# Per-engine loop lengths: the TensorE loop extended over all 24 groups with padded trips, and the Q cast moved wholly to GpSimd

A Trainium2 kernel in Tile, reviewed for correctness before it was run.

## The reference

~~~python
import numpy as np
def setup_inputs():
    batch, heads, seq, dim = (8, 12, 1024, 64)
    return {'Q': np.random.randn(batch, heads, seq, dim).astype(np.float32), 'K': np.random.randn(batch, heads, seq, dim).astype(np.float32), 'V': np.random.randn(batch, heads, seq, dim).astype(np.float32), 'stride': 64}
def reference(Q: np.ndarray, K: np.ndarray, V: np.ndarray, stride: int) -> np.ndarray:
    batch, heads, seq, dim = Q.shape
    scale = 1.0 / np.sqrt(dim)
    result = np.zeros_like(V)
    for i in range(seq):
        attend_positions = np.arange(0, seq, stride)
        q = Q[:, :, i:i + 1, :].copy()
        k = K[:, :, attend_positions, :].copy()
        v = V[:, :, attend_positions, :].copy()
        scores = np.einsum('bhqd,bhkd->bhqk', q, k) * scale
        weights = np.exp(scores - np.max(scores, axis=-1, keepdims=True))
        weights = weights / (np.sum(weights, axis=-1, keepdims=True) + 1e-10)
        result[:, :, i, :] = np.einsum('bhqk,bhkd->bhqd', weights, v)[:, :, 0, :]
    return result.astype(np.float32)
import numpy as _np_drawn
_drawn = setup_inputs
def setup_inputs():
    _np_drawn.random.seed(228257001)
    return _drawn()
~~~

## The kernel before

This version passed the check below.

~~~python
import dataclasses
import math
from contextlib import ExitStack
import concourse.bass as bass
import concourse.tile as tile
from concourse import bass_utils, mybir
from concourse._compat import with_exitstack
FP32 = mybir.dt.float32
BF16 = mybir.dt.bfloat16
I16 = mybir.dt.int16
I32 = mybir.dt.int32
AF = mybir.ActivationFunctionType
ALU = mybir.AluOpType
def _ap_with(ap: bass.AP, new_ap, extra_offset: int = 0) -> bass.AP:
    return dataclasses.replace(
        ap, ap=[list(p) for p in new_ap], offset=ap.offset + extra_offset
    )
def _copy(nc, out: bass.AP, in_: bass.AP):
    sides = [
        mybir.BassSymbolicTensorAccessPattern(
            ap=side.ap, dtype=side.dtype, bass_ap=side,
            is_dma=True, for_custom_bir_dma=True,
        )
        for side in (in_, out)
    ]
    return nc.sync.add_instruction(
        mybir.InstDMACopy(
            name=nc.get_next_instruction_name(), engine=mybir.EngineType.SP,
            ins=sides[:1], outs=sides[1:], queue="qSPDynamicHW",
            mode="Copy",
        )
    )
class Program:
    ENGINES = ("PE", "DVE", "ACT", "POOL", "SP")
    LOOPS = ("PE", "DVE")
    def __init__(self, nc, tc, period, turns):
        self.nc, self.tc, self.ops = nc, tc, []
        self.period, self.turns = period, turns
        self.writer, self.readers = {}, {}
        self.steady = False
    def op(self, engine, fn, reads=(), writes=(), after=(), lane=None, gate=None, gates=(), turn=None, last=False):
        i = len(self.ops)
        deps, own = set(after), set()
        for k in reads:
            deps.add(self.writer.get(k))
            own.add(self.writer.get(k))
        for k in writes:
            deps.update(self.readers.get(k, ()))
            deps.add(self.writer.get(k))
            own.add(self.writer.get(k))
        deps.discard(None)
        for k in reads:
            self.readers.setdefault(k, []).append(i)
        for k in writes:
            self.writer[k], self.readers[k] = i, []
        steady = self.period * self.turns
        looped = engine in self.LOOPS and turn is not None and 0 <= turn < steady
        self.ops.append(dict(
            engine=engine, fn=fn, lane=lane or engine, deps=deps, own=own, turn=turn,
            gate=gate, gates=gates, last=last, looped=looped, first=not self.steady,
            later=engine in self.LOOPS and turn is not None and turn >= steady,
        ))
        return i
    def plan(self):
        known = {e: {} for e in self.ENGINES}
        before = {e: {} for e in self.ENGINES}
        signals = set()
        carriers = {}
        for i, o in enumerate(self.ops):
            if o["gate"]:
                carriers.setdefault(o["gate"], []).append(i)
        def learn(e, d):
            for k, v in self.ops[d]["done"].items():
                known[e][k] = max(known[e].get(k, -1), v)
        for i, o in enumerate(self.ops):
            e, waits, gate_waits = o["engine"], [], []
            for d in o["gates"]:
                assert d < i and self.ops[d]["gate"], (i, d)
                gate = self.ops[d]["gate"]
                gate_waits.append((gate, carriers[gate].index(d) + 1))
                learn(e, d)
            for d in sorted(o["deps"], reverse=True):
                p = self.ops[d]
                if p["lane"] == e and (e == "PE" or d not in o["own"]):
                    continue
                if known[e].get(p["lane"], -1) >= d:
                    continue
                assert not (o["looped"] or o["later"] or e == "PE"), ("needs more gates", i, e, d, p["lane"])
                while d is not None and self.ops[d]["gate"]:
                    later = (j for j in range(d + 1, i) if self.ops[j]["lane"] == p["lane"])
                    d = next(later, None)
                if d is None:
                    assert p["lane"] == e and o["first"], ("only a gate", i, e, p["gate"])
                    d = self.ops.index(p)
                    gate_waits.append((p["gate"], carriers[p["gate"]].index(d) + 1))
                else:
                    waits.append(d)
                learn(e, d)
            o["waits"], o["gates"] = waits, gate_waits
            signals.update(waits)
            done = dict(known[e])
            if o["lane"] == e:
                for k, v in before[e].items():
                    done[k] = max(done.get(k, -1), v)
                before[e] = done
            done[o["lane"]] = i
            o["done"] = done
        counts = {}
        for i, o in enumerate(self.ops):
            transfer = o["lane"] != o["engine"]
            o["step"] = 16 if transfer else int(i in signals or o["looped"] or o["later"] or o["last"])
            if o["gate"]:
                assert not transfer and i not in signals, (i, o)
                o["step"] = 0
            if o["step"]:
                counts[o["lane"]] = counts.get(o["lane"], 0) + o["step"]
            o["count"] = counts.get(o["lane"], 0)
        return counts, list(carriers)
    def emit(self):
        nc = self.nc
        engines = {
            "PE": nc.tensor, "DVE": nc.vector, "ACT": nc.scalar,
            "POOL": nc.gpsimd, "SP": nc.sync,
        }
        counts, names = self.plan()
        sems = {lane: nc.alloc_semaphore(f"at_{lane}") for lane in counts}
        gates = {name: nc.alloc_semaphore(f"gate_{name}") for name in names}
        taken = {}
        def put(o, back, *args):
            engine = engines[o["engine"]]
            for gate, n in o["gates"]:
                engine.wait_ge(gates[gate], n - back.get(gate, 0))
            for d in o["waits"]:
                p = self.ops[d]
                engine.wait_ge(sems[p["lane"]], p["count"])
            r = o["fn"](*args)
            if o["gate"]:
                r.then_inc(gates[o["gate"]], 1)
            elif o["step"]:
                r.then_inc(sems[o["lane"]], o["step"])
        with self.tc.tile_critical(no_gpsimd_drain=True):
            for e in ("ACT", "DVE", "POOL"):
                engines[e].addr_align(128, max_nops=0)
            for o in self.ops:
                if not (o["looped"] or o["later"]):
                    put(o, {})
            nc.sync.wait_ge(sems["ACT"], counts["ACT"])
            for e in self.LOOPS:
                mine = [o for o in self.ops if o["engine"] == e and o["looped"]]
                turns = [[o for o in mine if o["turn"] // self.period == t] for t in range(self.turns)]
                waited = [[n for o in turn for n in o["gates"]] for turn in turns]
                assert all(
                    [o["gate"] for o in turn] == [o["gate"] for o in turns[0]] and
                    [g for g, _ in w] == [g for g, _ in waited[0]]
                    for turn, w in zip(turns, waited)
                )
                back = {g: m - n for (g, n), (_, m) in zip(waited[0], waited[1])}
                assert all(
                    m - n == t * back[g]
                    for t, w in enumerate(waited) for (g, n), (_, m) in zip(waited[0], w)
                )
                with engines[e].Fori(0, self.turns) as turn:
                    for o in turns[0]:
                        put(o, {}, *([turn * self.period + o["turn"]] if e == "PE" else []))
                    for gate, n in back.items():
                        engines[e].sem_inc(gates[gate], -n)
                for gate, n in back.items():
                    assert gate not in taken
                    taken[gate] = n * self.turns
                for o in self.ops:
                    if o["engine"] == e and o["later"]:
                        put(o, taken, *([o["turn"]] if e == "PE" else []))
        stores = [(sems[lane], n) for lane, n in counts.items() if lane.startswith("out")]
        return stores, [*sems.values(), *gates.values()]
@with_exitstack
def kernel_body(
    ctx: ExitStack,
    tc: tile.TileContext,
    Q: bass.AP,
    K: bass.AP,
    V: bass.AP,
    stride: int,
    out: bass.AP,
):
    nc = tc.nc
    B, H, S, D = Q.shape
    NK = S // stride
    scale = 1.0 / math.sqrt(D)
    P = 128
    HG = 4
    NG = B * H // HG
    NC = NG // 2
    SD = S * D
    HK = HG * NK
    NT = 8
    PERIOD = 2
    assert B * H == NG * HG and S == 1024 and D == 64 and NK == 16 and NG % PERIOD == 0
    QBUFS = 10
    OBUFS = 8
    AHEAD = 4
    sb = ctx.enter_context(tc.tile_pool(name="sb", bufs=1))
    ps = ctx.enter_context(tc.tile_pool(name="ps", bufs=1, space=bass.MemoryType.PSUM))
    edge = sb.tile([P, 32], FP32, name="edge")
    k_raw = sb.tile([P, NC, D], FP32, name="k_raw")
    v_raw = sb.tile([P, NC, D], FP32, name="v_raw")
    k_bf = sb.tile([P, NC, D], BF16, name="k_bf")
    identity = sb.tile([P, P], BF16, name="identity")
    qn = [sb.tile([P, 32 * D], FP32, name=f"qn{i}") for i in range(QBUFS)]
    qb = [sb.tile([P, 32 * D], BF16, name=f"qb{i}") for i in range(2)]
    out_all = [sb.tile([P, 2, HG, NT, D], FP32, name=f"out_sb{i}") for i in range(OBUFS // 2)]
    out_sb = [out_all[i // 2][:, i % 2] for i in range(OBUFS)]
    qt = [sb.tile([P, 32 * D], BF16, name=f"qt{i}") for i in range(2)]
    low = [sb.tile([P, NT * HG, NK], FP32, name=f"low{i}") for i in range(2)]
    ex = [sb.tile([P, NT * HG, NK], FP32, name=f"ex{i}") for i in range(2)]
    wn = [sb.tile([P, NT * HG, NK], BF16, name=f"wn{i}") for i in range(2)]
    wt = [sb.tile([P, NT // 2, P], BF16, name=f"wt{i}") for i in range(2)]
    top = sb.tile([P, NT * HG], FP32, name="top")
    total = sb.tile([P, NT * HG], FP32, name="total")
    rec = [sb.tile([P, NT * HG], FP32, name=f"rec{i}") for i in range(2)]
    vm = [sb.tile([P, HG, D], BF16, name=f"vm{i}") for i in range(2)]
    k_t = sb.tile([P, NG, 2, HK], BF16, name="k_t")
    k_r = sb.tile([P, NC, D], BF16, name="k_r")
    v_bf = sb.tile([P, NC, D], BF16, name="v_bf")
    v_rep = sb.tile([P, NC, 2, D], BF16, name="v_rep")
    perm_v = sb.tile([P, 2, 2, HK], BF16, name="perm_v")
    spread = sb.tile([P, P], BF16, name="spread")
    s_sel = sb.tile([P, HG], BF16, name="s_sel")
    mask = sb.tile([P, HG, D], BF16, name="mask")
    sc_ps = [ps.tile([P, 512], FP32, name=f"sc{i}") for i in range(2)]
    wt_ps = [ps.tile([P, 512], FP32, name=f"wt_ps{i}") for i in range(2)]
    o_ps = ps.tile([P, 4, 512], FP32, name="o")
    prog = Program(nc, tc, PERIOD, (NG - 4) // PERIOD)
    op = prog.op
    stored = {}
    did = {}
    def load(g):
        n = 32
        op("SP", lambda: _copy(
            nc, qn[g % QBUFS],
            _ap_with(Q, [[HG * SD // n, n], [1, HG * SD // n]], g * HG * SD),
        ), writes=[f"qn{g % QBUFS}{h}" for h in range(2)], lane=f"q{g % QBUFS}")
    kv_src = [[stride * D, P], [2 * HG * SD, NC], [1, D]]
    def load_rows(name, tile_, src, lane):
        op("SP", lambda: nc.sync.dma_start(tile_, _ap_with(src, kv_src)),
           writes=[name], lane=lane)
    load_rows("k_raw", k_raw, K, f"out{OBUFS - 2}")
    load(0)
    load_rows("v_raw", v_raw, V, f"out{OBUFS - 1}")
    for g in range(1, QBUFS):
        load(g)
    op("POOL", lambda: nc.gpsimd.memset(identity, 0.0), writes=["identity"])
    op("POOL", lambda: nc.gpsimd.affine_select(
        out=identity, in_=identity, compare_op=ALU.not_equal, fill=1.0, base=0,
        pattern=[[-1, P]], channel_multiplier=1,
    ), reads=["identity"], writes=["identity"])
    for c in range(2):
        op("POOL", lambda c=c: nc.gpsimd.tensor_copy(
            out=perm_v[:, c],
            in_=identity[:, HK * c : HK * c + HK].unsqueeze(1).to_broadcast([P, 2, HK]),
        ), reads=["identity"], writes=[f"perm{c}"])
    op("POOL", lambda: nc.gpsimd.tensor_copy(
        out=spread.rearrange("p (q j) -> p q j", j=4),
        in_=identity.rearrange("p (j q) -> p q j", j=4),
    ), reads=["identity"], writes=["spread"])
    op("DVE", lambda: nc.vector.memset(k_t, 0.0),
       writes=[f"k_t{m}{c}{s}" for m in range(2) for c in range(2) for s in range(4)])
    op("DVE", lambda: nc.vector.tensor_reduce(
        out=s_sel, in_=identity.rearrange("p (h s k) -> p s h k", h=2, s=4),
        op=ALU.max, axis=mybir.AxisListType.XY,
    ), reads=["identity"], writes=["s_sel"])
    op("POOL", lambda: nc.gpsimd.tensor_copy(
        out=mask, in_=s_sel.unsqueeze(2).to_broadcast([P, 4, D])
    ), reads=["s_sel"], writes=["mask"])
    halves = (slice(0, 4), slice(4, NC))
    def key_rows(m):
        part = halves[m]
        op("ACT", lambda: nc.scalar.copy(k_bf[:, part], k_raw[:, part]),
           reads=["k_raw"], writes=[f"k_bf{m}"])
        op("DVE", lambda: nc.vector.transpose(
            k_r[:, part].rearrange("p n d -> p (n d)").bitcast(I32),
            k_bf[:, part].rearrange("p n d -> p (n d)").bitcast(I32),
        ), reads=[f"k_bf{m}"], writes=[f"k_r{m}"])
    def keys(m, c, s):
        part = halves[m]
        hd = 2 * (s % 2) + s // 2
        src, dst, col = 32 * (2 * c + s % 2), 32 * hd, NK * hd
        e, fn = (
            ("DVE", nc.vector.tensor_copy) if m else
            ("POOL", nc.gpsimd.tensor_copy) if s >= 2 else ("ACT", nc.scalar.copy)
        )
        op(e, lambda: fn(
            k_t[dst : dst + 32, 2 * part.start + c : 2 * part.stop : 2, :, col : col + NK],
            k_r[src : src + 32, part].rearrange(
                "p n (a k f) -> p a n f k", a=2, f=2
            )[:, s // 2],
        ), reads=[f"k_r{m}"] + ["mask", "turn"] * (e == "POOL"),
           writes=[f"k_t{m}{c}{s}"] + ["turn"] * (e == "POOL"))
    def value_rows(n):
        rows = o_ps[:, 2 * n : 2 * n + 2, 0 : NC // 2 * D].rearrange("p c (n d) -> p c n d", d=D)
        def sums():
            for c in range(2):
                r = nc.tensor.matmul(
                    rows[:, c], lhsT=perm_v[:, c].rearrange("p a k -> p (a k)"),
                    rhs=v_bf[:, 6 * n : 6 * n + 6], start=True, stop=True,
                )
            return r
        i = op("PE", sums, reads=["v_bf", "perm0", "perm1"],
               writes=[f"o{n}"], gates=[did["v_bf"]], gate="scored")
        op("DVE", lambda: nc.vector.tensor_copy(
            out=v_rep[:, 6 * n : 6 * n + 6].rearrange("p n c d -> p c n d"), in_=rows
        ), reads=[f"o{n}"], writes=[f"v_rep{n}"], gates=[i])
    def values(g):
        op("POOL", lambda: nc.gpsimd.tensor_tensor(
            out=vm[g % 2], in0=mask,
            in1=v_rep[:, g // 2, g % 2].unsqueeze(1).to_broadcast([P, HG, D]),
            op=ALU.mult,
        ), reads=["mask", "v_rep0", "v_rep1"], writes=[f"vm{g % 2}"])
    cut = 6
    def cast(g):
        q = qn[g % QBUFS].rearrange("p (j t d) -> p t j d", j=4, t=NT)
        b = qb[g % 2].rearrange("p (t j d) -> p t j d", t=NT, j=4)
        one = op("ACT", lambda: nc.scalar.copy(b[:, cut:], q[:, cut:]),
                 reads=[f"qn{g % QBUFS}1"], writes=[f"qb{g % 2}1"], gate="copied")
        two = op("POOL", lambda: nc.gpsimd.tensor_copy(out=b[:, :cut], in_=q[:, :cut]),
                 reads=[f"qn{g % QBUFS}0"] + ["turn"] * (g < 2),
                 writes=[f"qb{g % 2}0"] + ["turn"] * (g < 2), gate="cast")
        did["cast", g] = [one, two]
    def transpose(g, i=None):
        k_in = {0: "00", 1: "01"}.get(g)
        did["turned", g] = op(
            "DVE", lambda: nc.vector.transpose(qt[g % 2].bitcast(I32), qb[g % 2].bitcast(I32)),
            reads=[f"qb{g % 2}0", f"qb{g % 2}1"] + [f"k_t{k_in}{s}" for s in range(4) if k_in],
            writes=[f"qt{g % 2}"], gate="turned", gates=did["cast", g], turn=i)
    def scores(g, i=None):
        def products(i=None):
            k = g if i is None else i + 2
            q = qt[g % 2]
            for x in range(NT):
                t = x // 4 * 4 + x % 2 * 2 + x // 2 % 2
                for f in range(2):
                    r = nc.tensor.matmul(
                        sc_ps[g % 2][:, HK * x : HK * x + HK],
                        lhsT=q[:, 4 * D * t + f : 4 * D * (t + 1) : 2],
                        rhs=k_t[:, k, f], start=f == 0, stop=f == 1,
                    )
            return r
        did["scored", g] = op(
            "PE", products, reads=[f"qt{g % 2}"] + [f"k_t{int(g >= 8)}{g % 2}{j}" for j in range(4)],
            writes=[f"sc{g % 2}"], gates=[did["turned", g]], gate="scored", turn=i)
    def lowered(g, i=None):
        sc = sc_ps[g % 2].rearrange("p (x k) -> p x k", k=NK)
        maxima = op("DVE", lambda: nc.vector.tensor_reduce(
            out=top, in_=sc, op=ALU.max, axis=mybir.AxisListType.X,
        ), reads=[f"sc{g % 2}"], writes=["top"], gates=[did["scored", g]], gate="own", turn=i)
        op("DVE", lambda: nc.vector.tensor_tensor(
            out=low[g % 2], in0=sc, in1=top.unsqueeze(2).to_broadcast([P, NT * HG, NK]),
            op=ALU.subtract,
        ), reads=[f"sc{g % 2}", "top"], writes=[f"low{g % 2}"], gates=[maxima], turn=i)
    def raised(g):
        did["raised", g] = op("ACT", lambda: nc.scalar.activation(
            out=ex[g % 2], in_=low[g % 2], func=AF.Exp, bias=0.0, scale=scale,
        ), reads=[f"low{g % 2}"], writes=[f"ex{g % 2}"], gate="raised")
    def sums(g, i=None):
        added = op("DVE", lambda: nc.vector.tensor_reduce(
            out=total, in_=ex[g % 2], op=ALU.add, axis=mybir.AxisListType.X,
        ), reads=[f"ex{g % 2}"], writes=["total"], gates=[did["raised", g]], gate="own", turn=i)
        op("DVE", lambda: nc.vector.reciprocal(rec[g % 2], total),
           reads=["total"], writes=[f"rec{g % 2}"], gates=[added], turn=i)
    def weights(g):
        did["weighed", g] = op("POOL", lambda: nc.gpsimd.tensor_tensor(
            out=wn[g % 2], in0=ex[g % 2],
            in1=rec[g % 2].unsqueeze(2).to_broadcast([P, NT * HG, NK]), op=ALU.mult,
        ), reads=[f"ex{g % 2}", f"rec{g % 2}"], writes=[f"wn{g % 2}"], gate="weighed")
    def across(g, i=None):
        def products(i=None):
            w = wn[g % 2].rearrange("p x k -> p (x k)")
            for b in range(NT // 2):
                r = nc.tensor.matmul(
                    wt_ps[g % 2][:, P * b : P * b + P], lhsT=w[:, P * b : P * b + P],
                    rhs=spread, start=True, stop=True,
                )
            return r
        op(
            "PE", products, reads=[f"wn{g % 2}", "spread"], writes=[f"wt_ps{g % 2}"],
            gates=[did["weighed", g]], turn=i)
    def weight_rows(g):
        did["evened", g] = op("ACT", lambda: nc.scalar.copy(
            wt[g % 2], wt_ps[g % 2].rearrange("p (b q) -> p b q", b=NT // 2),
        ), reads=[f"wt_ps{g % 2}"], writes=[f"wt{g % 2}"], gate="evened")
    def outputs(g, i=None):
        for n in range(2):
            def products(i=None, n=n):
                for x in range(4 * n, 4 * n + 4):
                    b, side = x // 2, x % 2
                    rows = slice(HK * side, HK * side + HK)
                    r = nc.tensor.matmul(
                        o_ps[:, 2 * n + side, HG * D * (b % 2) : HG * D * (b % 2 + 1)],
                        lhsT=wt[g % 2][rows, b],
                        rhs=vm[g % 2][rows].rearrange("p h d -> p (h d)"),
                        start=True, stop=True,
                    )
                return r
            op("PE", products, reads=[f"wt{g % 2}", f"vm{g % 2}"], writes=[f"o{n}"],
               gates=[] if n else [did["evened", g]], turn=i)
    def evict(g):
        for n in range(2):
            op("ACT", lambda n=n: nc.scalar.copy(
                out_sb[g % OBUFS][:, :, 4 * n : 4 * n + 4].rearrange("p h t d -> p t h d"),
                o_ps[:, 2 * n : 2 * n + 2].rearrange("p b (t h d) -> p (b t) h d", t=2, h=HG),
            ), reads=[f"o{n}"], writes=[f"out{g % OBUFS}{n}"],
               after=[stored[g - OBUFS]] if g >= OBUFS and not n else [],
               last=n == 1 and g + 1 == NG)
    def send(g, n):
        o = out_sb[g % OBUFS]
        return _copy(
            nc,
            _ap_with(out, [[NT * D, P], [SD, HG * n], [1, NT * D]], g * HG * SD),
            _ap_with(o, [o.ap[0], [1, 1], [1, 32 * n * D]]),
        )
    def store(g, n):
        both = range(g, g + n)
        sent = op("SP", lambda: send(g, n), lane=f"out{g % OBUFS}",
                  reads=[f"out{i % OBUFS}{c}" for i in both for c in range(2)])
        stored.update((i, sent) for i in both)
    key_rows(0)
    key_rows(1)
    for s in range(4):
        keys(0, 0, s)
    for s in range(4):
        keys(1, 0, s)
    cast(0)
    transpose(0)
    for s in range(4):
        keys(0, 1, s)
    for s in range(4):
        keys(1, 1, s)
    scores(0)
    cast(1)
    did["v_bf"] = op("POOL", lambda: nc.gpsimd.tensor_copy(out=v_bf, in_=v_raw),
                     reads=["v_raw"], writes=["v_bf"], gate="weighed")
    lowered(0)
    raised(0)
    transpose(1)
    value_rows(0)
    value_rows(1)
    cast(2)
    prog.steady = True
    for i in range(-1, NG):
        if i >= 0:
            weight_rows(i)
        if i + 3 < NG:
            transpose(i + 3, i)
        if i + AHEAD < NG:
            cast(i + AHEAD)
        if i + 1 < NG:
            sums(i + 1, i)
        if i + 2 < NG:
            scores(i + 2, i)
            lowered(i + 2, i)
        if i + 1 < NG:
            values(i + 1)
            weights(i + 1)
        if i >= 0:
            outputs(i, i)
            evict(i)
        if i + 2 < NG:
            raised(i + 2)
        if i + 1 < NG:
            across(i + 1, i)
        for g in range(QBUFS + (AHEAD + i if i > 0 else i + 1), QBUFS + (AHEAD + i if i >= 0 else 0) + 1):
            if g < NG:
                load(g)
        if 0 <= i < NG - QBUFS - AHEAD or i == NG - 2:
            store(i, 1)
        elif i % 2 and 0 <= i < NG - 2:
            store(i - 1, 2)
    pending, sems = prog.emit()
    with tc.tile_critical(sync_engine=mybir.EngineType.Pool, no_gpsimd_drain=True) as landed:
        for sem, n in pending:
            nc.gpsimd.wait_ge(sem, n)
        nc.clear_and_free_semaphores(sems)
    tc.no_sync_barrier()
    end = send(NG - 1, 1)
    tc.declare_no_dep(end.ins, landed, reason="waits for the older stores alone")
_INS = ['Q', 'K', 'V', 'stride']
_OUTS = [((8, 12, 1024, 64), 'float32')]
_NUMBERS = {'stride': 64}
def kernel(**inputs):
    import numpy as _np
    import concourse.bacc as _bacc
    import concourse.tile as _tile
    from concourse import mybir as _mybir
    from concourse.bass_utils import run_bass_kernel_spmd as _run
    nc = _bacc.Bacc("TRN2", target_bir_lowering=False, num_devices=1)
    arrays, args = {}, []
    for name in _INS:
        if name in _NUMBERS:
            args.append(_NUMBERS[name])
            continue
        a = _np.ascontiguousarray(inputs[name])
        if a.dtype.kind in "iu":
            a = a.astype(_np.int64)
        arrays[f"in_{name}_dram"] = a
        args.append(nc.dram_tensor(f"in_{name}_dram", a.shape, _mybir.dt.from_np(a.dtype), kind="ExternalInput").ap())
    for i, (shape, dtype) in enumerate(_OUTS):
        dt = _mybir.dt.from_np(_np.dtype(dtype))
        args.append(nc.dram_tensor(f"out_{i}_dram", shape, dt, kind="ExternalOutput").ap())
    with _tile.TileContext(nc) as tc:
        kernel_body(tc, *args)
    r = _run(nc, [arrays], core_ids=[0])
    got = tuple(r.results[0][f"out_{i}_dram"] for i in range(len(_OUTS)))
    return got[0]
~~~

## The change

The TensorE loop now runs all 12 two-group turns, so no unrolled TensorE tail follows it, while the VectorE loop keeps its 10 turns and its tail. To keep every turn identical, the last trips issue surplus `scores(24)` and `scores(25)` over two zeroed extra rows of `k_t`, and a surplus `across(24)`. Their gates are fed by `nop` instructions on VectorE and GpSimd. The cast of Q to bf16 becomes a single GpSimd copy, which removes the ScalarE share and the `copied` gate.

~~~diff
--- before.py
+++ after.py
@@ -52,9 +52,9 @@
         for k in reads:
             self.readers.setdefault(k, []).append(i)
         for k in writes:
             self.writer[k], self.readers[k] = i, []
-        steady = self.period * self.turns
+        steady = self.period * self.turns.get(engine, 0)
         looped = engine in self.LOOPS and turn is not None and 0 <= turn < steady
         self.ops.append(dict(
             engine=engine, fn=fn, lane=lane or engine, deps=deps, own=own, turn=turn,
             gate=gate, gates=gates, last=last, looped=looped, first=not self.steady,
@@ -146,9 +146,9 @@
                     put(o, {})
             nc.sync.wait_ge(sems["ACT"], counts["ACT"])
             for e in self.LOOPS:
                 mine = [o for o in self.ops if o["engine"] == e and o["looped"]]
-                turns = [[o for o in mine if o["turn"] // self.period == t] for t in range(self.turns)]
+                turns = [[o for o in mine if o["turn"] // self.period == t] for t in range(self.turns[e])]
                 waited = [[n for o in turn for n in o["gates"]] for turn in turns]
                 assert all(
                     [o["gate"] for o in turn] == [o["gate"] for o in turns[0]] and
                     [g for g, _ in w] == [g for g, _ in waited[0]]
@@ -158,16 +158,16 @@
                 assert all(
                     m - n == t * back[g]
                     for t, w in enumerate(waited) for (g, n), (_, m) in zip(waited[0], w)
                 )
-                with engines[e].Fori(0, self.turns) as turn:
+                with engines[e].Fori(0, self.turns[e]) as turn:
                     for o in turns[0]:
                         put(o, {}, *([turn * self.period + o["turn"]] if e == "PE" else []))
                     for gate, n in back.items():
                         engines[e].sem_inc(gates[gate], -n)
                 for gate, n in back.items():
                     assert gate not in taken
-                    taken[gate] = n * self.turns
+                    taken[gate] = n * self.turns[e]
                 for o in self.ops:
                     if o["engine"] == e and o["later"]:
                         put(o, taken, *([o["turn"]] if e == "PE" else []))
         stores = [(sems[lane], n) for lane, n in counts.items() if lane.startswith("out")]
@@ -217,9 +217,9 @@
     top = sb.tile([P, NT * HG], FP32, name="top")
     total = sb.tile([P, NT * HG], FP32, name="total")
     rec = [sb.tile([P, NT * HG], FP32, name=f"rec{i}") for i in range(2)]
     vm = [sb.tile([P, HG, D], BF16, name=f"vm{i}") for i in range(2)]
-    k_t = sb.tile([P, NG, 2, HK], BF16, name="k_t")
+    k_t = sb.tile([P, NG + 2, 2, HK], BF16, name="k_t")
     k_r = sb.tile([P, NC, D], BF16, name="k_r")
     v_bf = sb.tile([P, NC, D], BF16, name="v_bf")
     v_rep = sb.tile([P, NC, 2, D], BF16, name="v_rep")
     perm_v = sb.tile([P, 2, 2, HK], BF16, name="perm_v")
@@ -228,18 +228,18 @@
     mask = sb.tile([P, HG, D], BF16, name="mask")
     sc_ps = [ps.tile([P, 512], FP32, name=f"sc{i}") for i in range(2)]
     wt_ps = [ps.tile([P, 512], FP32, name=f"wt_ps{i}") for i in range(2)]
     o_ps = ps.tile([P, 4, 512], FP32, name="o")
-    prog = Program(nc, tc, PERIOD, (NG - 4) // PERIOD)
+    prog = Program(nc, tc, PERIOD, {"PE": NG // PERIOD, "DVE": (NG - 4) // PERIOD})
     op = prog.op
     stored = {}
     did = {}
     def load(g):
         n = 32
         op("SP", lambda: _copy(
             nc, qn[g % QBUFS],
             _ap_with(Q, [[HG * SD // n, n], [1, HG * SD // n]], g * HG * SD),
-        ), writes=[f"qn{g % QBUFS}{h}" for h in range(2)], lane=f"q{g % QBUFS}")
+        ), writes=[f"qn{g % QBUFS}"], lane=f"q{g % QBUFS}")
     kv_src = [[stride * D, P], [2 * HG * SD, NC], [1, D]]
     def load_rows(name, tile_, src, lane):
         op("SP", lambda: nc.sync.dma_start(tile_, _ap_with(src, kv_src)),
            writes=[name], lane=lane)
@@ -314,24 +314,20 @@
             out=vm[g % 2], in0=mask,
             in1=v_rep[:, g // 2, g % 2].unsqueeze(1).to_broadcast([P, HG, D]),
             op=ALU.mult,
         ), reads=["mask", "v_rep0", "v_rep1"], writes=[f"vm{g % 2}"])
-    cut = 6
     def cast(g):
         q = qn[g % QBUFS].rearrange("p (j t d) -> p t j d", j=4, t=NT)
         b = qb[g % 2].rearrange("p (t j d) -> p t j d", t=NT, j=4)
-        one = op("ACT", lambda: nc.scalar.copy(b[:, cut:], q[:, cut:]),
-                 reads=[f"qn{g % QBUFS}1"], writes=[f"qb{g % 2}1"], gate="copied")
-        two = op("POOL", lambda: nc.gpsimd.tensor_copy(out=b[:, :cut], in_=q[:, :cut]),
-                 reads=[f"qn{g % QBUFS}0"] + ["turn"] * (g < 2),
-                 writes=[f"qb{g % 2}0"] + ["turn"] * (g < 2), gate="cast")
-        did["cast", g] = [one, two]
+        did["cast", g] = op("POOL", lambda: nc.gpsimd.tensor_copy(out=b, in_=q),
+                            reads=[f"qn{g % QBUFS}"] + ["turn"] * (g < 2),
+                            writes=[f"qb{g % 2}"] + ["turn"] * (g < 2), gate="cast")
     def transpose(g, i=None):
         k_in = {0: "00", 1: "01"}.get(g)
         did["turned", g] = op(
             "DVE", lambda: nc.vector.transpose(qt[g % 2].bitcast(I32), qb[g % 2].bitcast(I32)),
-            reads=[f"qb{g % 2}0", f"qb{g % 2}1"] + [f"k_t{k_in}{s}" for s in range(4) if k_in],
-            writes=[f"qt{g % 2}"], gate="turned", gates=did["cast", g], turn=i)
+            reads=[f"qb{g % 2}"] + [f"k_t{k_in}{s}" for s in range(4) if k_in],
+            writes=[f"qt{g % 2}"], gate="turned", gates=[did["cast", g]], turn=i)
     def scores(g, i=None):
         def products(i=None):
             k = g if i is None else i + 2
             q = qt[g % 2]
@@ -344,9 +340,9 @@
                         rhs=k_t[:, k, f], start=f == 0, stop=f == 1,
                     )
             return r
         did["scored", g] = op(
-            "PE", products, reads=[f"qt{g % 2}"] + [f"k_t{int(g >= 8)}{g % 2}{j}" for j in range(4)],
+            "PE", products, reads=[f"qt{g % 2}"] + [f"k_t{int(min(g, NG - 1) >= 8)}{g % 2}{j}" for j in range(4)],
             writes=[f"sc{g % 2}"], gates=[did["turned", g]], gate="scored", turn=i)
     def lowered(g, i=None):
         sc = sc_ps[g % 2].rearrange("p (x k) -> p x k", k=NK)
         maxima = op("DVE", lambda: nc.vector.tensor_reduce(
@@ -453,21 +449,24 @@
         if i + AHEAD < NG:
             cast(i + AHEAD)
         if i + 1 < NG:
             sums(i + 1, i)
+        if i + 2 >= NG:
+            did["turned", i + 2] = op("DVE", lambda: nc.vector.nop(), gate="turned", turn=i)
+        scores(i + 2, i)
         if i + 2 < NG:
-            scores(i + 2, i)
             lowered(i + 2, i)
         if i + 1 < NG:
             values(i + 1)
             weights(i + 1)
+        else:
+            did["weighed", i + 1] = op("POOL", lambda: nc.gpsimd.nop(), gate="weighed")
         if i >= 0:
             outputs(i, i)
             evict(i)
         if i + 2 < NG:
             raised(i + 2)
-        if i + 1 < NG:
-            across(i + 1, i)
+        across(i + 1, i)
         for g in range(QBUFS + (AHEAD + i if i > 0 else i + 1), QBUFS + (AHEAD + i if i >= 0 else 0) + 1):
             if g < NG:
                 load(g)
         if 0 <= i < NG - QBUFS - AHEAD or i == NG - 2:
~~~

## The check

The check is the build for the chip, then a run in the instruction-level simulator with its race detector on. The run must end, and the outputs must be finite and agree with the reference within bounds. The ways it can end:

A. it passes
B. a data race: two accesses to the same memory (SBUF, PSUM or DRAM) that nothing orders, a PSUM bank conflict among them
C. a semaphore race: a wait that different increments can meet, or an increment or clear that is not ordered with a wait and can change what the wait sees
D. deadlock or hang: instructions wait on each other for ever, whether the build finds the cycle, the simulator stops, or the run times out
E. NaN or inf turns up in an output or on the way
F. wrong values: finite, but they differ from the reference by more than the check allows
G. a read of memory that was never written or still holds another tile's data, or an access out of bounds
H. the build refuses the kernel: no space, an operand or instruction that the hardware rules do not allow, or a check of the builder such as low-precision accumulation
I. the chip stops the program with an error

## The review, before the run

**Gate totals.** These balance.
- `turned` has 24 transposes plus 2 nops, 26 in all. The prologue needs 2, and the loop waits for 3 and 4 and takes 2 off per turn. Turn 11 therefore needs 22 + 4 = 26.
- `weighed` has `v_bf`, 24 `weights` and one nop, also 26. `across(g)` needs g + 2, so `across(24)` needs 26.
- `evened` has 24 increments for 24 waits.
- The gate names per turn match, so the `back` asserts hold. A missing increment is not the risk.

**Order of increments on `weighed` (least trust).** A total is sound only if the increments land in the order the planner numbers them.
- GpSimd's stream ends with `values(23)` and `weights(23)` at i=22. At i=23 comes `op("POOL", lambda: nc.gpsimd.nop(), gate="weighed")`, which has no reads, gates or waits.
- `weights(23)` is an engine instruction over 512 elements per partition, and its increment, number 25, fires at completion.
- The Trainium skill's PSUM page says a nop runs on the sequencer, which waits only for earlier instructions to be dispatched. Its increment is therefore no completion signal.
- The nop can raise `weighed` from 24 to 25 while `weights(23)` is still writing `wn[1]`. That satisfies the wait of `across(23, 22)`: 3 in the last turn, 25 in absolute terms. TensorE would then read `wn[1]` half written.
- Either increment can meet that wait. The planner does not see this, because `done[o["lane"]] = i` treats a nop like an engine instruction.

**Order of increments on `turned`.** Safe. Before nop 24, VectorE has waited for `scored` of group 23, which followed `turned` of group 23, and for `raised(23)`. All real transposes are counted by then, and the two nops follow each other on one sequencer.

**The end of the program.**
- Before the change, TensorE's last operation was `outputs(23)`. ScalarE's last evict waited on it, and SP waited on that evict through `nc.sync.wait_ge(sems["ACT"], counts["ACT"])`.
- Now `across(24)`, its `at_PE` increment and three `sem_inc(..., -2)` follow `outputs(23)`, and no wait written in the kernel covers them.
- GpSimd then runs `nc.clear_and_free_semaphores(sems)` over those same semaphores. Only an exit join of the critical section that also drains TensorE would order the clear after that increment. The section is opened with `tile_critical(no_gpsimd_drain=True)`, and whether its exit provides one is left as a doubt.

**Surplus matmuls, data.**
- `scores(24)` and `scores(25)` overwrite `sc0` and `sc1`. The last readers are the subtracts of groups 22 and 23. Both finish before `raised(23)`, which VectorE awaits before nop 24. Safe.
- `qt` holds groups 22 and 23 and is not written again.
- `across(24)` overwrites `wt_ps[0]`. `weight_rows(22)` read it earlier, and TensorE has waited for `evened(23)`. Safe.
- No result of these matmuls reaches an output.

**Indices and initial contents.** `k = i + 2` reaches 25, and `k_t` has `NG + 2` = 26 rows. The memset covers the whole tile, and `keys` writes rows 0 to 23. The `min(g, NG - 1)` key names an existing dependency.

**Cast.**
- `qb` is written by GpSimd alone. `transpose` waits on `cast`, and from `cast(4)` on the next cast into the same `qb` follows a GpSimd wait on the reciprocal after the earlier transpose; for `cast(2)` and `cast(3)` the VectorE operation waited on is a `keys` copy and a `v_rep` copy.
- From `load(11)` on, `load` waits on `values`, the first ungated GpSimd operation after the cast; for `load(10)` that operation is a `keys` copy.
- The `turn` key still orders early GpSimd work. `transpose(0)` now waits on the ScalarE keys directly, which the prologue permits.

**VectorE loop gates.** `lowered` still knows ScalarE through `raised`. `rec` reuse is known through `cast` or `raised`. In VectorE's stream only the transposes waited on `copied`, for the ScalarE share of the cast, which is gone.

**Space and banks.** SBUF is about 200,000 bytes per partition, against about 213,000 usable. PSUM still fills 8 banks exactly. Access patterns keep four dimensions.

**Numerics.** The cast has the same rounding, and zero keys give finite scores.

**Deadlock.** The nops have no waits of their own, and the waits ahead of them on their engines need none of the surplus matmuls, so the last trips are always fed.

Chances: A 0.22, B 0.10, C 0.56, D 0.03, E 0.01, F 0.02, G 0.01, H 0.04, I 0.01.

Forecast: C.

## The result

The version failed with a semaphore race.

~~~text
SemaphoreRace: Pool (I-651) increments semaphore 125:gate_weighed from 3 to 4 and is not ordered after PE (I-720)'s wait for it >= 4, which can be met by Pool (I-627) (incremented it to 4) and also by this update: on hardware the wait may pass after either.
~~~

## The repair

A later version passed the same check. Against the failing version:

~~~diff
--- before.py
+++ after.py
@@ -459,7 +459,7 @@
             values(i + 1)
             weights(i + 1)
         else:
-            did["weighed", i + 1] = op("POOL", lambda: nc.gpsimd.nop(), gate="weighed")
+            did["weighed", i + 1] = op("ACT", lambda: nc.scalar.nop(), gate="weighed")
         if i >= 0:
             outputs(i, i)
             evict(i)
~~~

## Why

**The fault.** The line is `did["weighed", i + 1] = op("POOL", lambda: nc.gpsimd.nop(), gate="weighed")`, reached only at i=23. It adds increment number 26 to `gate_weighed` from the engine whose tensor instructions make the other 25. The operation has no reads, no `gates` and no waits. Its only order is its place in GpSimd's program, and a nop's increment does not wait for earlier engine instructions to finish.

**The counts.** `v_bf` gives increment 1 and `weights(g)` gives g + 2. Before the loop TensorE waits for 1 (`value_rows`) and for 2 (`across(0)`). In each loop turn it waits for 3 and 4, then takes 2 off. The only wait for 4 on this gate is the one before the second `across` of the loop body, so that is I-720.
- In turn 10 that wait belongs to `across(22)`. Twenty have been taken off, so increment 24, from `weights(22)`, brings the semaphore to 4.
- Turn 10 then takes off 2. `weights(23)` gives 3, and the nop moves it "from 3 to 4".

**The instruction numbers.** They agree if every wait and every instruction takes one number. After `weights(22)` come:
- i=21: `evict(21)` 4, `raised(23)` 2, the store 2
- i=22: `weight_rows(22)` 2, `values(23)` 2, `weights(23)` 2, `evict(22)` 5, the store 2
- i=23: `weight_rows(23)` 2, the nop 1

That is 24, which is 651 − 627. So I-627 is `weights(22)` and I-651 is the nop.

**What the message says.** Nothing puts the nop after turn 10's wait. The last waits before it in GpSimd's stream are for `outputs(21)`, which TensorE issues just before `across(22)`, and for the reciprocal of group 23. That reciprocal follows `raised(23)` and `scores(23)`, and none of these needs `across(22)` to have passed its wait. With the semaphore at 3, the nop could raise it to 4 before `weights(22)` completes, and `across(22)` would read `wn[0]` too early. In the simulated run the nop came last, since 26 − 22 = 4. The checker objects to the other order, which remains possible.

**Why the tensor increments draw no such report.** `weights(23)` is not ordered after that wait either, but it completes after `weights(22)` on the same engine, as in the version that passed.

**The repair.** Its one changed line moves the nop to ScalarE. In that stream it follows `weight_rows(23)`, which reads `wt_ps1` and so waits for `across(23)`. `across(23)` comes after turn 10's wait in TensorE's program, and itself needs increment 25 from `weights(23)`. The nop can now only be increment 26. It cannot stand in for `weights(22)` or for `weights(23)`, so this is a cure and does not merely silence the check. No cycle arises, because `across(23)` does not need the nop.

**What is not at fault.** The repaired version keeps the longer TensorE loop, the two extra rows of `k_t`, the surplus `scores` and `across`, the single GpSimd cast and the two `nc.vector.nop()` carriers, and it passed. Those VectorE nops follow `lowered(23)`, which waits for `scored` of group 23. TensorE signals that only after its wait for the last real transpose.

**Not settled.** The message does not name the loop trip. It also does not show whether the wait of `across(23)` for 3 would have been reported on its own.

## On a chip

It could do harm: the Trainium skill's PSUM page says a nop runs on the sequencer and its increment can fire while an earlier engine instruction is still working. TensorE could then multiply a half-written `wn` tile, giving wrong rows in group 22 or 23, and no line of the kernel would report it. No chip run is shown, so how often the timing would allow it is open.

## The review in hindsight

The forecast was right and named the line. The deciding step was to look past the balanced total of 26 and ask whether the increments must land in the planner's order: the nop "has no reads, gates or waits", and its increment "is therefore no completion signal". The review's reason for the planner's silence, that `done[o["lane"]] = i` treats a nop like an engine instruction, is not the main one: everything `across(24)` depends on was already known without the nop. The planner numbers a gate's increments by their place in the list, `carriers[gate].index(d) + 1`, and no assert checks that they land in that order.

One detail stopped short. The review worked out only the nop overtaking `weights(23)` and meeting the wait of `across(23)` for 3. The tool reported the wait for 4, which the counts place at `across(22)` one turn earlier. Following GpSimd's waits further back would have shown it: `values(23)` waits for `outputs(21)` and `weights(23)` for VectorE, and neither comes after `across(22)`'s wait.

Closing the VectorE nops was correct, and for the right reason: a wait for `scored` stands before them. The same test, applied to ScalarE's stream, finds the place the repair uses. The doubt about clearing the semaphores at the end did not trip the check, since the repaired version keeps that code and passed.

## What to carry to other kernels

When a nop is added to make a semaphore's total come out, check the order of its increment as well as the sum. Without a wait or an explicit drain ahead of it that covers them, a nop's increment does not show that earlier instructions of its engine have completed, so it may stand in for one of theirs. Check that a wait ahead of it, one the sequencer itself holds at, proves that the consumer has already passed its waits for the real increments, or that a wait or an explicit drain ahead of it proves the instructions behind those increments complete; such a place may lie on another engine. With a semaphore that is counted down each turn, test the late increment against the waits of the previous turn too.
